# A change to a kernel

A Trainium2 kernel in Tile. Each change is traced through the code before it is run; then its result is given, and at the end why.

## The inputs

From the reference program:

~~~python
D_MODEL = 1024
BATCH = 1
SEQ = 512
DEPTH = 2
MIX_WIDTH = D_MODEL // 2
N_BRANCH = 3
NORM_EPS = 1e-6
SGU_GROUPS = 4
SGU_CHUNK = 128
SGU_WIDTH = MIX_WIDTH
SGU_GROUP_DIM = SGU_WIDTH // SGU_GROUPS
SWA_HEADS = 8
SWA_KV_HEADS = 2
SWA_HEAD_DIM = MIX_WIDTH // SWA_HEADS
SWA_GROUP = SWA_HEADS // SWA_KV_HEADS
WINDOW = 128
ROPE_THETA = 500000.0
ROPE_DIM = SWA_HEAD_DIM // 4
DN_HEADS = 4
DN_HEAD_DIM = MIX_WIDTH // DN_HEADS
DN_CONV = 4
DN_CHUNK = 64
D_FF = ((8 * D_MODEL // 3 + 255) // 256) * 256
IN_WIDTHS = (SGU_WIDTH, SGU_WIDTH,
             SWA_HEADS * SWA_HEAD_DIM, SWA_KV_HEADS * SWA_HEAD_DIM, SWA_KV_HEADS * SWA_HEAD_DIM,
             3 * MIX_WIDTH, MIX_WIDTH, DN_HEADS, DN_HEADS,
             N_BRANCH * D_MODEL)
IN_COLS = sum(IN_WIDTHS)
kernel_name = 'hybrid_gated_parallel_mixers'
_first_inputs = setup_inputs
~~~

The reference program's inputs, by name, type and shape:

~~~text
x: float32 [1, 512, 1024]
positions: int32 [1, 512]
attn_norm: float32 [2, 1024]
w_in: float32 [2, 1024, 6920]
sgu_ln_g: float32 [2, 512]
sgu_ln_b: float32 [2, 512]
sgu_w: float32 [2, 4, 128, 128]
sgu_b: float32 [2, 4, 128]
attn_sinks: float32 [2, 8]
dn_conv_w: float32 [2, 4, 1536]
dn_a_log: float32 [2, 4]
dn_dt_bias: float32 [2, 4]
dn_norm: float32 [2, 128]
w_branch: float32 [2, 3, 512, 1024]
w_out: float32 [2, 1024, 1024]
ffn_norm: float32 [2, 1024]
w_gate_up: float32 [2, 1024, 5632]
w_down: float32 [2, 2816, 1024]
final_norm: float32 [1024]
~~~

## The kernel

This version passes the check below.

~~~python
import math
from contextlib import ExitStack
import numpy as np
import concourse.bass as bass
import concourse.tile as tile
from concourse import mybir
from concourse._compat import with_exitstack
F32 = mybir.dt.float32
F32R = mybir.dt.float32r
I32 = mybir.dt.int32
AF = mybir.ActivationFunctionType
ALU = mybir.AluOpType
PE = mybir.EngineType.PE
AX = mybir.AxisListType
P = 128
T = 512
NCH = T // P
D = 1024
KT = D // P
DEPTH = 2
FF = 2816
KF = FF // P
EPS = 1e-6
HEAD_PERM = [0, 4, 1, 5, 2, 6, 3, 7]
LEVELS = [16, 32]
CI_QKV, CI_U, CI_Q, CI_V, CI_Z, CI_G = 0, 12, 16, 20, 24, 28
N_CI = 52
N_PAGES = 37
N_ROT = 8
N_PG2 = 12
def f32_bits(v, bits):
    m, e = math.frexp(v)
    return math.ldexp(round(m * (1 << bits)), e - bits)
@with_exitstack
def hybrid_kernel(ctx, tc, x0, pos, wi, wkv, wb, wo, wg, wd, gn, convw, lng, lnb, sguw, sgub,
                  sinks, alog, dtb, dnn, out, depth=DEPTH, dbg=None):
    nc = tc.nc
    PSUM = bass.MemoryType.PSUM
    dbg = dbg or {}
    const = ctx.enter_context(tc.tile_pool(name="const", bufs=1))
    lay = ctx.enter_context(tc.tile_pool(name="lay", bufs=1))
    base = ctx.enter_context(tc.tile_pool(name="base", bufs=1))
    wst = ctx.enter_context(tc.tile_pool(name="wst", bufs=3))
    psum = ctx.enter_context(tc.tile_pool(name="psum", bufs=4, space=PSUM))
    dram = ctx.enter_context(tc.tile_pool(name="dram", bufs=1, space=bass.MemoryType.DRAM))
    pages = ctx.enter_context(tc.tile_pool(name="pages", bufs=N_PAGES))
    uid = [0]
    def nm(s):
        uid[0] += 1
        return f"{s}_{uid[0]}"
    def pgf(shape, name):
        return pages.tile(shape, F32, tag="pg", name=nm(name))
    def rot(name):
        return base.tile([P, T], F32, tag="rot", name=nm(name), bufs=N_ROT)
    def pgr(name):
        return pages.tile([P, T], F32R, tag="pg", name=nm(name))
    def mm_bank():
        return psum.tile([P, 512], F32, tag="mm", name=nm("mm"))
    def mx_bank():
        return psum.tile([P, 512], F32, tag="mx", name=nm("mx"))
    def cst(shape, name, dt=F32):
        return const.tile(shape, dt, name=name, tag=name)
    ones = cst([P, P], "ones")
    nc.gpsimd.memset(ones, 1.0)
    def tri(name, pattern, base_, cm, cmp):
        t = cst([P, P], name)
        nc.gpsimd.affine_select(t, ones, pattern=pattern, compare_op=cmp, fill=0.0, base=base_,
                                channel_multiplier=cm)
        return t
    ident = tri("ident", [[1, P]], 0, -1, ALU.is_equal)
    tri_le = tri("tri_le", [[1, P]], 0, -1, ALU.is_ge)
    tri_gt = tri("tri_gt", [[-1, P]], 0, 1, ALU.is_gt)
    blk = {}
    for b in (16, 32, 64):
        t = cst([P, P], f"blk{b}")
        v = t.rearrange("p (n b) -> p n b", b=b)
        nc.gpsimd.affine_select(v, ones.rearrange("p (n b) -> p n b", b=b), pattern=[[-b, P // b], [0, b]],
                                compare_op=ALU.is_ge, fill=0.0, base=0, channel_multiplier=1)
        nc.gpsimd.affine_select(v, v, pattern=[[b, P // b], [0, b]],
                                compare_op=ALU.is_ge, fill=0.0, base=b - 1, channel_multiplier=-1)
        blk[b] = t
    lm = {}
    for b in LEVELS:
        t = cst([P, P], f"lm{b}")
        nc.gpsimd.tensor_tensor(t, blk[2 * b], blk[b], ALU.subtract)
        nc.gpsimd.tensor_tensor(t, t, tri_le, ALU.mult)
        lm[b] = t
    amask = cst([P, 2, P], "amask")
    zer = cst([P, P], "zer")
    nc.gpsimd.memset(zer, 0.0)
    nc.gpsimd.affine_select(amask[:, 0, :], zer, pattern=[[1, P]], compare_op=ALU.is_gt, fill=-1e30, base=0,
                            channel_multiplier=-1)
    nc.gpsimd.affine_select(amask[:, 1, :], zer, pattern=[[-1, P]], compare_op=ALU.is_ge, fill=-1e30, base=0,
                            channel_multiplier=1)
    half = cst([P, 16], "half")
    nc.vector.memset(half, 0.5)
    nhalf = cst([P, 16], "nhalf")
    nc.vector.memset(nhalf, -0.5)
    cosT = cst([P, NCH, 8], "cosT")
    sinT = cst([P, NCH, 8], "sinT")
    def rope_tables():
        with tc.tile_pool(name="rope", bufs=1) as rp:
            pi32 = rp.tile([P, NCH], I32, name="pi32")
            nc.sync.dma_start(pi32, pos)
            pf = rp.tile([P, NCH], F32, name="pf")
            nc.vector.tensor_copy(pf, pi32)
            inv = rp.tile([P, NCH, 8], F32, name="inv")
            for j in range(8):
                nc.vector.memset(inv[:, :, j:j + 1], float(np.float32(500000.0) ** np.float32(-(2 * j) / 16.0)))
            ang = rp.tile([P, NCH, 8], F32, name="ang")
            nc.vector.tensor_tensor(ang, inv, pf.unsqueeze(2).broadcast_to([P, NCH, 8]), ALU.mult)
            magic = 12582912.0
            n = rp.tile([P, NCH, 8], F32, name="n")
            nh = rp.tile([P, NCH, 8], F32, name="nh")
            nc.vector.tensor_scalar(n, ang, 1.0 / (2 * math.pi), magic, ALU.mult, ALU.add)
            nc.vector.tensor_scalar(n, n, magic, None, ALU.subtract)
            nc.vector.tensor_scalar(nh, n, 1.0 / 4096, magic, ALU.mult, ALU.add)
            nc.vector.tensor_scalar(nh, nh, magic, 4096.0, ALU.subtract, ALU.mult)
            nc.vector.tensor_tensor(n, n, nh, ALU.subtract)
            c1 = f32_bits(2 * math.pi, 12)
            c2 = f32_bits(2 * math.pi - c1, 12)
            c3 = 2 * math.pi - c1 - c2
            for c in (c1, c2, c3):
                for m in (nh, n):
                    nc.vector.scalar_tensor_tensor(ang, m, -c, ang, ALU.mult, ALU.add)
            lim = float(np.nextafter(np.float32(math.pi), np.float32(0)))
            nc.vector.tensor_scalar(ang, ang, lim, -lim, ALU.min, ALU.max)
            nc.scalar.activation(sinT, ang, AF.Sin)
            w = rp.tile([P, NCH, 8], F32, name="w")
            nc.vector.tensor_scalar(ang, ang, math.pi / 2, None, ALU.add)
            nc.vector.tensor_scalar(w, ang, math.pi, -2 * math.pi, ALU.is_gt, ALU.mult)
            nc.vector.tensor_tensor(ang, ang, w, ALU.add)
            nc.vector.tensor_scalar(ang, ang, lim, -lim, ALU.min, ALU.max)
            nc.scalar.activation(cosT, ang, AF.Sin)
    def wload(src, n=1024):
        st = wst.tile([P, 1024], F32, tag="st", name=nm("st"))
        hi = wst.tile([P, 1024], F32R, tag="wh", name=nm("wh"))
        lo = wst.tile([P, 1024], F32R, tag="wl", name=nm("wl"))
        nc.sync.dma_start(st[:, :n], src)
        nc.scalar.copy(hi[:, :n], st[:, :n])
        nc.vector.tensor_tensor(lo[:, :n], st[:, :n], hi[:, :n].bitcast(F32), ALU.subtract)
        return hi, lo
    def fm_acc(ps, w, off, xs, first, last):
        wh, wl = w
        for i, (xh, xl) in enumerate(xs):
            sl = slice(off + i * P, off + (i + 1) * P)
            nc.tensor.matmul(ps, lhsT=wh[:, sl], rhs=xh, start=first and i == 0, stop=False)
            nc.tensor.matmul(ps, lhsT=wh[:, sl], rhs=xl, start=False, stop=False)
            nc.tensor.matmul(ps, lhsT=wl[:, sl], rhs=xh, start=False, stop=last and i == len(xs) - 1)
    def fm_tile(src, xs):
        ps = mm_bank()
        fm_acc(ps, wload(src), 0, xs, True, True)
        return ps
    def tm_group(srcs, width, xs):
        banks = [mm_bank() for _ in range(NCH)]
        for j, src in enumerate(srcs):
            wh, wl = wload(src, 2 * width)
            for c in range(NCH):
                tk = slice(c * P, (c + 1) * P)
                for kk in range(2):
                    xh, xl = xs[2 * j + kk]
                    sl = slice(kk * width, (kk + 1) * width)
                    o = banks[c][:, :width]
                    nc.tensor.matmul(o, lhsT=xh[:, tk], rhs=wh[:, sl], start=j == 0 and kk == 0, stop=False)
                    nc.tensor.matmul(o, lhsT=xh[:, tk], rhs=wl[:, sl], start=False, stop=False)
                    nc.tensor.matmul(o, lhsT=xl[:, tk], rhs=wh[:, sl], start=False, stop=j == 3 and kk == 1)
        return banks
    gnt = cst([P, 2 * DEPTH + 1, KT], "gnt")
    nc.sync.dma_start(gnt, gn)
    def split_hl(k):
        return (base.tile([P, T], F32R, tag=f"hH{k}", name=nm("hH")),
                base.tile([P, T], F32R, tag=f"hL{k}", name=nm("hL")))
    class Norm:
        def __init__(self, gi, final=False):
            self.gi = gi
            self.final = final
            self.acc = rot("sqacc")
            self.xs = []
        def add(self, k, xt):
            g = gnt[:, self.gi, k:k + 1]
            if not self.final:
                xh, xl = split_hl(k)
                nc.scalar.activation(xh, xt, AF.Copy, scale=g)
                nc.vector.scalar_tensor_tensor(xl, xt, g, xh.bitcast(F32), ALU.mult, ALU.subtract)
                self.xs.append((xh, xl))
            if k == 0:
                nc.scalar.activation(self.acc, xt, AF.Square)
            else:
                sq = rot("sq")
                nc.scalar.activation(sq, xt, AF.Square)
                nc.gpsimd.tensor_tensor(self.acc, self.acc, sq, ALU.add)
        def finish(self):
            ps = mx_bank()
            for c in range(NCH):
                nc.tensor.matmul(ps[:, c:c + 1], lhsT=self.acc[:, c * P:(c + 1) * P], rhs=ones[:, 0:1],
                                 start=True, stop=True)
            ms = base.tile([P, NCH], F32, tag="ms", name=nm("ms"), bufs=2)
            nc.vector.tensor_scalar(ms, ps[:, :NCH], 1.0 / D, EPS, ALU.mult, ALU.add)
            self.rst = base.tile([P, NCH], F32, tag="rst", name=nm("rst"), bufs=2)
            nc.gpsimd.tensor_tensor(self.rst, ms, nhalf[:, :NCH], ALU.pow)
            dg = rot("dg")
            nc.vector.tensor_tensor(dg.rearrange("p (c t) -> p c t", c=NCH),
                                    ident.unsqueeze(1).broadcast_to([P, NCH, P]),
                                    self.rst.unsqueeze(2).broadcast_to([P, NCH, P]), ALU.mult)
            pr = mx_bank()
            nc.tensor.matmul(pr, lhsT=ones, rhs=dg, start=True, stop=True)
            self.rep = base.tile([P, T], F32, tag="rep", name=nm("rep"))
            nc.vector.tensor_copy(self.rep, pr)
    xscr = dram.tile([KT, P, T], F32, name="xscr")
    def dump(name, ap):
        if name in dbg:
            nc.sync.dma_start(dbg[name], ap)
    def layer(l, norm):
        xs = norm.xs
        rst, rep = norm.rst, norm.rep
        def lp(shape, name, src, pool=lay):
            t = pool.tile(shape, F32, tag=name, name=nm(name))
            nc.sync.dma_start(t, src)
            return t
        cw = lp([P, 12, 4], "cw", convw[l])
        snk = lp([P, 8], "snk", sinks[l])
        al = lp([P, 4], "al", alog[l])
        db = lp([P, 4], "db", dtb[l])
        dn = lp([P, P], "dn", dnn[l])
        wsT = lp([P, 4, P], "wsT", sguw[l])
        bsr = lp([P, 4, P], "bsr", sgub[l])
        nc.gpsimd.tensor_tensor(wsT, wsT, tri_le.unsqueeze(1).broadcast_to([P, 4, P]), ALU.mult)
        nsnk = lay.tile([P, 8], F32, tag="nsnk", name=nm("nsnk"))
        nc.vector.tensor_scalar(nsnk, snk, -1.0, None, ALU.mult)
        rst8 = lay.tile([P, NCH], F32, tag="rst8", name=nm("rst8"))
        nc.vector.tensor_scalar(rst8, rst, 0.125, None, ALU.mult)
        def br_tiles():
            return [pgr("brH") for i in range(4)], [pgr("brL") for i in range(4)]
        kraw = pgf([P, NCH, P], "kraw")
        ba = lay.tile([P, NCH, 8], F32, tag="ba", name=nm("ba"))
        banks = tm_group([wkv[l, j] for j in range(4)], 264, xs)
        vt = pgf([P, NCH, P], "vt")
        for c in range(NCH):
            r = rst[:, c:c + 1]
            nc.scalar.activation(kraw[:, c, :], banks[c][:, 0:128], AF.Copy, scale=r)
            nc.scalar.activation(vt[:, c, :], banks[c][:, 128:256], AF.Copy, scale=r)
            nc.vector.tensor_scalar(ba[:, c, :], banks[c][:, 256:264], r, None, ALU.mult)
        def small(name, n=16, bufs=1):
            return lay.tile([P, n], F32, tag=name, name=nm(name), bufs=bufs)
        def v44(t):
            return t.rearrange("p (c h) -> p c h", h=4)
        bet = small("bet")
        nc.vector.tensor_scalar(v44(bet), ba[:, :, 0:4], -1.0, 80.0, ALU.mult, ALU.min)
        nc.scalar.activation(bet, bet, AF.Exp)
        nc.vector.tensor_scalar(bet, bet, 1.0, None, ALU.add)
        nc.vector.reciprocal(bet, bet)
        sx = small("sx")
        nc.vector.tensor_tensor(v44(sx), ba[:, :, 4:8], db.unsqueeze(1).broadcast_to([P, NCH, 4]), ALU.add)
        se = small("se")
        nc.vector.scalar_tensor_tensor(se, sx, -1.0, sx, ALU.mult, ALU.min)
        nc.scalar.activation(se, se, AF.Exp)
        sz = small("sz")
        nc.vector.tensor_scalar(sz, se, 2.0, None, ALU.add)
        nc.vector.reciprocal(sz, sz)
        nc.vector.tensor_tensor(sz, sz, se, ALU.mult)
        sz2 = small("sz2")
        nc.vector.tensor_tensor(sz2, sz, sz, ALU.mult)
        spl = small("spl")
        nc.vector.tensor_scalar(spl, sz2, 1.0 / 17, None, ALU.mult)
        for kk in (15, 13, 11, 9, 7, 5, 3):
            nc.vector.scalar_tensor_tensor(spl, spl, 1.0 / kk, sz2, ALU.add, ALU.mult)
        nc.vector.scalar_tensor_tensor(spl, spl, 1.0, sz, ALU.add, ALU.mult)
        nc.vector.tensor_scalar(sx, sx, 0.0, None, ALU.max)
        nc.vector.scalar_tensor_tensor(spl, spl, 2.0, sx, ALU.mult, ALU.add)
        ea = small("ea", 4)
        nc.scalar.activation(ea, al, AF.Exp)
        nc.vector.tensor_scalar(ea, ea, -1.0, None, ALU.mult)
        gg = small("gg")
        nc.vector.tensor_tensor(v44(gg), v44(spl), ea.unsqueeze(1).broadcast_to([P, NCH, 4]), ALU.mult)
        pg = mx_bank()
        for i, lt in enumerate((tri_le, tri_gt, ones)):
            nc.tensor.matmul(pg[:, 16 * i:16 * i + 16], lhsT=lt, rhs=gg, start=True, stop=True)
        ex = small("ex", 48)
        nc.scalar.activation(ex, pg[:, :48], AF.Exp)
        egc, ekd, ecd = ex[:, 0:16], ex[:, 16:32], ex[:, 32:48]
        negc = small("negc")
        nc.vector.tensor_scalar(negc, egc, -1.0, None, ALU.mult)
        dump("gg", gg)
        dump("ex", ex)
        dump("bet", bet)
        zg = [pgf([P, T], "zg") for c in range(NCH)]
        def dn_proj(gi):
            qk, vv = [], []
            for hl in range(2):
                h = 2 * gi + hl
                t2 = [pgf([P, T], "dk"), pgf([P, T], "dq")]
                tv = pgf([P, T], "dv")
                for which, dst in ((1, t2[0]), (0, t2[1]), (2, tv)):
                    ti = which * 4 + h
                    ps = fm_tile(wi[l, CI_QKV + ti], xs)
                    pre = rot("pre")
                    nc.vector.tensor_tensor(pre, ps, rep, ALU.mult)
                    cv = rot("cv")
                    nc.vector.tensor_scalar(cv, pre, cw[:, ti, 3:4], None, ALU.mult)
                    for i in (2, 1, 0):
                        n = 3 - i
                        nc.vector.scalar_tensor_tensor(cv[:, n:], pre[:, :T - n], cw[:, ti, i:i + 1], cv[:, n:],
                                                       ALU.mult, ALU.add)
                    nc.scalar.activation(dst, cv, AF.Silu)
                qk.append(t2)
                vv.append(tv)
            return qk, vv
        def dn_group(gi, qk, vv, wk):
            hs = [2 * gi, 2 * gi + 1]
            def wt(shape, name, bufs=1):
                return wk.tile(shape, F32, tag=name, name=nm(name), bufs=bufs)
            def h2(t):
                return t[:, :256].rearrange("p (h i) -> p h i", h=2)
            def bc(m):
                return m.unsqueeze(1).broadcast_to([P, 2, P])
            def colb(t, i):
                return t[:, i:i + 2].unsqueeze(2).broadcast_to([P, 2, P])
            blkscr = dram.tile([8, 16 * 1032], F32, name=nm("blkscr"), tag=f"blkscr{gi}")
            las, kns, fqs = [], [], []
            for c in range(NCH):
                tk = slice(c * P, (c + 1) * P)
                col = [4 * c + h for h in hs]
                pt = mx_bank()
                pq = mx_bank()
                for hl in range(2):
                    nc.tensor.transpose(pt[:, hl * P:(hl + 1) * P], qk[hl][0][:, tk], ident)
                    nc.tensor.transpose(pt[:, 256 + hl * P:256 + (hl + 1) * P], vv[hl][:, tk], ident)
                    nc.tensor.transpose(pq[:, hl * P:(hl + 1) * P], qk[hl][1][:, tk], ident)
                ss = wt([P, 4], "ss", 4)
                jk = wt([P, P], "ojk", 2)
                for hl in range(2):
                    nc.scalar.activation(jk, pt[:, hl * P:(hl + 1) * P], AF.Square, accum_out=ss[:, hl:hl + 1])
                    nc.scalar.activation(jk, pq[:, hl * P:(hl + 1) * P], AF.Square, accum_out=ss[:, 2 + hl:3 + hl])
                nc.vector.tensor_scalar(ss, ss, EPS, None, ALU.add)
                nk = wt([P, 2], "nk", 2)
                nc.gpsimd.tensor_tensor(nk, ss[:, 0:2], half[:, :2], ALU.pow)
                sj = wt([P, 2], "sj", 2)
                nc.vector.reciprocal(sj, ss[:, 0:2])
                nc.vector.tensor_tensor(sj, sj, bet[:, col[0]:col[0] + 2], ALU.mult)
                kds = wt([P, 2], "kds", 2)
                nc.vector.tensor_tensor(kds, sj, ekd[:, col[0]:col[0] + 2], ALU.mult)
                fqs.append(ss)
                kn = pgf([P, 2, 2, P], "kn")
                nc.vector.tensor_tensor(kn[:, 0], pt[:, 0:256].rearrange("p (h d) -> p h d", h=2), colb(kds, 0), ALU.mult)
                nc.vector.tensor_tensor(kn[:, 1], pt[:, 256:512].rearrange("p (h d) -> p h d", h=2), colb(nk, 0), ALU.mult)
                kns.append(kn)
                lg = wt([P, 2, P], "lg", 1)
                pe_ = mx_bank()
                for hl in range(2):
                    nc.gpsimd.tensor_scalar(lg[:, hl, :], tri_gt, gg[:, col[hl]:col[hl] + 1], 1.0, ALU.mult, ALU.mult)
                    nc.tensor.matmul(pe_[:, hl * P:(hl + 1) * P], lhsT=lg[:, hl, :], rhs=tri_le, start=True, stop=True)
                dc = wt([P, 2, P], "dc", 2)
                nc.scalar.activation(dc, h2(pe_), AF.Exp)
                nc.gpsimd.tensor_tensor(dc, dc, bc(tri_le), ALU.mult)
                pgm = mx_bank()
                la = pgf([P, 2, 2, P], "la")
                for hl in range(2):
                    o = pgm[:, hl * 256:(hl + 1) * 256].rearrange("p (a i) -> p a i", a=2)
                    for a in range(2):
                        nc.tensor.matmul(o[:, a, :], lhsT=qk[hl][0][:, tk], rhs=qk[hl][a][:, tk],
                                         start=True, stop=True)
                    nc.vector.scalar_tensor_tensor(la[:, hl], o, sj[:, hl:hl + 1], bc(dc[:, hl, :]),
                                                   ALU.mult, ALU.mult)
                las.append(la)
                nc.gpsimd.dma_start(blkscr[2 * c:2 * c + 2, :P * P].rearrange("h (j i) -> j h i", i=P), la[:, :, 0, :])
            nx = wt([64, 16, 16], "nx")
            nc.gpsimd.dma_start(nx, blkscr.rearrange("m (n r) -> m n r", r=2064)[:, :, 0:2048]
                                .rearrange("m n (j x) -> (m n) j x", x=P)[:, :, 0:16])
            nc.vector.tensor_scalar(nx, nx, -1.0, None, ALU.mult)
            tb = wt([64, 16, 16], "tb")
            nc.gpsimd.memset(tb, 0.0)
            nc.gpsimd.memset(tb.rearrange("p a b -> p (a b)")[:, 0:256:17], 1.0)
            prd = wt([64, 240], "prd")
            for i in range(1, 16):
                v = prd[:, :i * i].rearrange("p (c k) -> p c k", k=i)
                nc.vector.tensor_tensor(v, tb[:, 0:i, 0:i].rearrange("p k c -> p c k"),
                                        nx[:, 0:i, i].unsqueeze(1).broadcast_to([64, i, i]), ALU.mult)
                nc.vector.tensor_reduce(tb[:, i, 0:i], v, axis=AX.X, op=ALU.add)
            ub = wt([64, 16, 16], "ub")
            nc.vector.tensor_copy(ub, tb.rearrange("p i c -> p c i"))
            tcol = []
            for t, n_ in ((tb, "t"), (ub, "u")):
                sc_ = dram.tile([64, 256], F32, name=nm("sc" + n_), tag=f"sc{n_}{gi}")
                nc.gpsimd.dma_start(sc_, t.rearrange("p a b -> p (a b)"))
                cc = wt([P, 8, 16], n_ + "c")
                nc.gpsimd.dma_start(cc, sc_.rearrange("(m n) (i c) -> (n i) m c", n=8, c=16))
                tcol.append(cc)
            S = None
            for c in range(NCH):
                tk = slice(c * P, (c + 1) * P)
                col = [4 * c + h for h in hs]
                la, kn = las[c], kns[c]
                def expand(cc, name):
                    t = wt([P, 2, P], name, 2)
                    for hl in range(2):
                        nc.gpsimd.tensor_tensor(t[:, hl].rearrange("p (n b) -> p n b", b=16),
                                                cc[:, 2 * c + hl, :].unsqueeze(1).broadcast_to([P, 8, 16]),
                                                blk[16].rearrange("p (n b) -> p n b", b=16), ALU.mult)
                    return t
                Tm = expand(tcol[0], "Tm")
                U = expand(tcol[1], "U")
                for b in (16, 32):
                    bm = wt([P, 2, P], "bm", 2)
                    nc.gpsimd.tensor_tensor(bm, la[:, :, 0, :], bc(lm[b]), ALU.mult)
                    py = mx_bank()
                    for hl in range(2):
                        nc.tensor.matmul(py[:, hl * P:(hl + 1) * P], lhsT=bm[:, hl, :], rhs=Tm[:, hl, :],
                                         start=True, stop=True)
                    ys = wt([P, 2, P], "ys", 2)
                    nc.scalar.copy(ys, h2(py))
                    pz = mx_bank()
                    if b == 16:
                        for hl in range(2):
                            nc.tensor.matmul(pz[:, hl * P:(hl + 1) * P], lhsT=U[:, hl, :], rhs=ys[:, hl, :],
                                             start=True, stop=True)
                        nc.vector.tensor_tensor(Tm, Tm, h2(pz), ALU.subtract)
                        U = wt([P, 2, P], "U", 2)
                        for hl in range(2):
                            nc.vector.transpose(U[:, hl, :], Tm[:, hl, :])
                    else:
                        for hl in range(2):
                            nc.tensor.matmul(pz[:, hl * P:(hl + 1) * P], lhsT=ys[:, hl, :], rhs=U[:, hl, :],
                                             start=True, stop=True)
                            nc.tensor.matmul(pz[0:64, 256 + hl * 64:256 + (hl + 1) * 64], lhsT=U[0:64, hl, 0:64],
                                             rhs=ys[0:64, hl, 0:64], start=True, stop=True)
                        nc.vector.tensor_tensor(Tm[0:64, :, 0:64], Tm[0:64, :, 0:64],
                                                pz[0:64, 256:384].rearrange("p (h i) -> p h i", h=2), ALU.subtract)
                        nc.vector.tensor_tensor(U, U, h2(pz), ALU.subtract)
                py = mx_bank()
                for hl in range(2):
                    nc.tensor.matmul(py[64:128, hl * 64:(hl + 1) * 64], lhsT=la[0:64, hl, 0, 64:128],
                                     rhs=Tm[0:64, hl, 0:64], start=True, stop=True)
                ys = wt([P, 2, P], "ys", 2)
                nc.scalar.copy(ys[64:128, :, 0:64], py[64:128, 0:128].rearrange("p (h i) -> p h i", h=2))
                pz = mx_bank()
                for hl in range(2):
                    nc.tensor.matmul(pz[0:64, hl * 64:(hl + 1) * 64], lhsT=ys[64:128, hl, 0:64],
                                     rhs=U[64:128, hl, 64:128], start=True, stop=True)
                nc.vector.tensor_scalar(U[0:64, :, 64:128], pz[0:64, 0:128].rearrange("p (h i) -> p h i", h=2),
                                        -1.0, None, ALU.mult)
                if c == 0 and gi == 0:
                    dump("U", U)
                    dump("la", la)
                if c > 0:
                    pk = mx_bank()
                    x_ = wt([P, 2, P], "x")
                    for hl in range(2):
                        nc.tensor.matmul(pk[:, hl * P:(hl + 1) * P], lhsT=qk[hl][0][:, tk], rhs=S[:, hl, :],
                                         start=True, stop=True)
                    for hl in range(2):
                        nc.vector.scalar_tensor_tensor(x_[:, hl, :], pk[:, hl * P:(hl + 1) * P],
                                                       negc[:, col[hl]:col[hl] + 1], kn[:, 1, hl, :],
                                                       ALU.mult, ALU.add)
                else:
                    x_ = kn[:, 1]
                pY = mx_bank()
                for hl in range(2):
                    nc.tensor.matmul(pY[:, hl * P:(hl + 1) * P], lhsT=U[:, hl, :], rhs=x_[:, hl, :],
                                     start=True, stop=True)
                y = wt([P, 2, P], "y", 1)
                nc.scalar.copy(y, h2(pY))
                Sp = S
                if c < NCH - 1:
                    pS = mx_bank()
                    for hl in range(2):
                        nc.tensor.matmul(pS[:, hl * P:(hl + 1) * P], lhsT=kn[:, 0, hl, :], rhs=y[:, hl, :],
                                         start=True, stop=True)
                    Sn = wt([P, 2, P], "S", 2)
                    if c == 0:
                        nc.vector.tensor_copy(Sn, h2(pS))
                    else:
                        for hl in range(2):
                            nc.vector.scalar_tensor_tensor(Sn[:, hl, :], S[:, hl, :], ecd[:, col[hl]:col[hl] + 1],
                                                           pS[:, hl * P:(hl + 1) * P], ALU.mult, ALU.add)
                    S = Sn
                o_ = wt([P, 2, P], "o", 2)
                if c > 0:
                    pq = mx_bank()
                    for hl in range(2):
                        nc.tensor.matmul(pq[:, hl * P:(hl + 1) * P], lhsT=qk[hl][1][:, tk], rhs=Sp[:, hl, :],
                                         start=True, stop=True)
                    nc.vector.tensor_tensor(o_, h2(pq), colb(egc, col[0]), ALU.mult)
                pa = mx_bank()
                for hl in range(2):
                    nc.tensor.matmul(pa[:, hl * P:(hl + 1) * P], lhsT=la[:, hl, 1, :], rhs=y[:, hl, :],
                                     start=True, stop=True)
                if c > 0:
                    nc.vector.tensor_tensor(o_, h2(pa), o_, ALU.add)
                else:
                    nc.scalar.copy(o_, h2(pa))
                ms = wt([P, 2], "oms", 2)
                jk = wt([P, P], "ojk", 2)
                for hl in range(2):
                    nc.scalar.activation(jk, o_[:, hl, :], AF.Square, accum_out=ms[:, hl:hl + 1])
                f = wt([P, 2], "of", 2)
                nc.vector.tensor_scalar(ms, ms, 1.0 / P, None, ALU.mult)
                nc.vector.scalar_tensor_tensor(f, fqs[c][:, 2:4], P * EPS, ms, ALU.mult, ALU.add)
                nc.gpsimd.tensor_tensor(f, f, nhalf[:, :2], ALU.pow)
                for hl in range(2):
                    zh = zg[c][:, hs[hl] * P:(hs[hl] + 1) * P]
                    nc.vector.scalar_tensor_tensor(zh, o_[:, hl, :], f[:, hl:hl + 1], zh, ALU.mult, ALU.mult)
        def sgu(aH, aL):
            lg_ = pgf([P, T], "lng")
            lb_ = pgf([P, T], "lnb")
            nc.sync.dma_start(lg_, lng[l])
            nc.sync.dma_start(lb_, lnb[l])
            banks = tm_group([wi[l, CI_V + j] for j in range(4)], 512, xs)
            vns = []
            for c in range(NCH):
                gv = pgf([P, T], "gv")
                nc.scalar.activation(gv, banks[c], AF.Gelu_apprx_tanh, scale=rst[:, c:c + 1])
                vns.append(gv)
            us = []
            for m in range(4):
                ps = fm_tile(wi[l, CI_U + m], xs)
                u = pgf([P, T], "u")
                nc.vector.tensor_tensor(u, ps, rep, ALU.mult)
                nc.scalar.activation(u, u, AF.Gelu_apprx_tanh)
                us.append(u)
            for c in range(NCH):
                gv = vns[c]
                st6 = lay.tile([P, 6], F32, tag="st6", name=nm("st6"), bufs=2)
                nc.vector.bn_stats(st6, gv)
                mv = lay.tile([P, 2], F32, tag="mv", name=nm("mv"), bufs=2)
                nc.vector.bn_aggr(mv, st6)
                rs = lay.tile([P, 1], F32, tag="rs", name=nm("rs"), bufs=2)
                nc.vector.tensor_scalar(rs, mv[:, 1:2], EPS, None, ALU.add)
                nc.gpsimd.tensor_tensor(rs, rs, nhalf[:, 0:1], ALU.pow)
                nc.vector.tensor_scalar(gv, gv, mv[:, 0:1], rs, ALU.subtract, ALU.mult)
                nc.gpsimd.tensor_tensor(gv, gv, lg_, ALU.mult)
                nc.gpsimd.tensor_tensor(gv, gv, lb_, ALU.add)
                pm = mx_bank()
                for g in range(4):
                    nc.tensor.matmul(pm[:, g * P:(g + 1) * P], lhsT=gv[:, g * P:(g + 1) * P], rhs=wsT[:, g, :],
                                     start=True, stop=True)
                mx = rot("mxd").rearrange("p (g t) -> p g t", g=4)
                nc.vector.tensor_tensor(mx, pm.rearrange("p (g t) -> p g t", g=4), bsr, ALU.add)
                tk = slice(c * P, (c + 1) * P)
                for g in range(4):
                    nc.gpsimd.tensor_tensor(mx[:, g, :], mx[:, g, :], us[g][:, tk], ALU.mult)
                    nc.scalar.copy(aH[g][:, tk], mx[:, g, :])
                    nc.vector.tensor_tensor(aL[g][:, tk], mx[:, g, :], aH[g][:, tk].bitcast(F32), ALU.subtract)
        def attention(get_br):
            banks = tm_group([wi[l, CI_Q + j] for j in range(4)], 512, xs)
            qks = []
            for c in range(NCH):
                qk = pgf([P, 8, 64], "aq")
                nc.scalar.activation(qk.rearrange("p h d -> p (h d)"), banks[c], AF.Copy,
                                     scale=rst8[:, c:c + 1])
                qks.append(qk)
            kT = pgf([P, NCH, P], "kT")
            bH = bL = None
            def rope(t, c, nh):
                x4 = t[:, :, 0:16].rearrange("p h (a d) -> p h a d", a=2)
                ra = lay.tile([P, 8, 2, 8], F32, tag="ra", name=nm("ra"))[:, :nh]
                rb = lay.tile([P, 8, 2, 8], F32, tag="rb", name=nm("rb"))[:, :nh]
                for a in range(2):
                    nc.gpsimd.tensor_tensor(ra[:, :, a, :], x4[:, :, a, :],
                                            cosT[:, c, :].unsqueeze(1).broadcast_to([P, nh, 8]), ALU.mult)
                    nc.gpsimd.tensor_tensor(rb[:, :, a, :], x4[:, :, a, :],
                                            sinT[:, c, :].unsqueeze(1).broadcast_to([P, nh, 8]), ALU.mult)
                nc.gpsimd.tensor_tensor(x4[:, :, 0, :], ra[:, :, 0, :], rb[:, :, 1, :], ALU.subtract)
                nc.gpsimd.tensor_tensor(x4[:, :, 1, :], ra[:, :, 1, :], rb[:, :, 0, :], ALU.add)
            for c in range(NCH):
                qk = qks[c]
                rope(qk, c, 8)
                rope(kraw[:, c, :].rearrange("p (h d) -> p h d", h=2), c, 2)
                pq = mx_bank()
                pk = mx_bank()
                for j in range(4):
                    nc.tensor.transpose(pq[:, j * P:(j + 1) * P],
                                        qk[:, 2 * j:2 * j + 2, :].rearrange("p h d -> p (h d)"), ident)
                nc.tensor.transpose(pk[:, :P], kraw[:, c, :], ident)
                qT = pgf([P, 4, P], "qT")
                nc.scalar.copy(qT, pq.rearrange("p (j t) -> p j t", j=4))
                nc.scalar.copy(kT[:, c, :], pk[:, :P])
                c0 = max(c - 1, 0)
                nb = c - c0 + 1
                w = nb * P
                den = lay.tile([P, 8], F32, tag="den", name=nm("den"), bufs=2)
                PT = []
                for j in range(4):
                    pl = mx_bank()
                    mxv = lay.tile([P, 2], F32, tag="mxv", name=nm("mxv"), bufs=2)
                    pr = pgf([P, 2, 256], "pr")
                    for a in range(2):
                        rows = slice(a * 64, (a + 1) * 64)
                        o = pl[:, a * 256:a * 256 + w]
                        nc.tensor.matmul(o.rearrange("p (b t) -> p b t", t=P), lhsT=qT[rows, j, :],
                                         rhs=kT[rows, c0:c + 1, :], start=True, stop=True)
                        nc.vector.tensor_tensor_reduce(pr[:, a, :w], o,
                                                       amask[:, 2 - nb:, :].rearrange("p b t -> p (b t)"),
                                                       1.0, -3e38, ALU.add, ALU.max, accum_out=mxv[:, a:a + 1])
                    ng = lay.tile([P, 2], F32, tag="ng", name=nm("ng"), bufs=2)
                    nc.vector.scalar_tensor_tensor(ng, mxv, -1.0, nsnk[:, 2 * j:2 * j + 2], ALU.mult, ALU.min)
                    es = lay.tile([P, 2], F32, tag="es", name=nm("es"), bufs=2)
                    rsum = lay.tile([P, 2], F32, tag="rsum", name=nm("rsum"), bufs=2)
                    nc.vector.tensor_tensor(es, ng, nsnk[:, 2 * j:2 * j + 2], ALU.subtract)
                    nc.scalar.activation(es, es, AF.Exp)
                    for a in range(2):
                        nc.scalar.activation(pr[:, a, :w], pr[:, a, :w], AF.Exp, bias=ng[:, a:a + 1],
                                             accum_out=rsum[:, a:a + 1])
                    nc.vector.tensor_tensor(den[:, 2 * j:2 * j + 2], rsum, es, ALU.add)
                    pp = mx_bank()
                    for a in range(2):
                        for bb in range(nb):
                            i = a * nb + bb
                            nc.tensor.transpose(pp[:, i * P:(i + 1) * P], pr[:, a, bb * P:(bb + 1) * P], ident)
                    pT = pgf([P, 4, P], "pT")
                    nc.scalar.copy(pT[:, :2 * nb, :], pp[:, :2 * w].rearrange("p (i t) -> p i t", t=P))
                    PT.append(pT)
                nc.vector.reciprocal(den, den)
                po = mx_bank()
                with tc.manual_schedule(engines={PE}):
                    for j in range(4):
                        for a in range(2):
                            i = 2 * j + a
                            for bb in range(nb):
                                nc.tensor.matmul(po[:, i * 64:(i + 1) * 64], lhsT=PT[j][:, a * nb + bb, :],
                                                 rhs=vt[:, c0 + bb, a * 64:(a + 1) * 64],
                                                 start=bb == 0, stop=bb == nb - 1)
                ob = pgf([P, 8, 64], "ob")
                nc.vector.tensor_tensor(ob, po.rearrange("p (h d) -> p h d", h=8),
                                        den.unsqueeze(2).broadcast_to([P, 8, 64]), ALU.mult)
                if bH is None:
                    bH, bL = get_br()
                to_branch([ob.rearrange("p h d -> p (h d)")[:, i * P:(i + 1) * P] for i in range(4)], bH, bL, c)
        def to_branch(srcs, bH, bL, c):
            tk = slice(c * P, (c + 1) * P)
            pt = mx_bank()
            for i, s in enumerate(srcs):
                nc.tensor.transpose(pt[:, i * P:(i + 1) * P], s, ident)
            for i in range(len(srcs)):
                nc.scalar.copy(bH[i][:, tk], pt[:, i * P:(i + 1) * P])
                nc.vector.tensor_tensor(bL[i][:, tk], pt[:, i * P:(i + 1) * P], bH[i][:, tk].bitcast(F32),
                                        ALU.subtract)
        merged = [None] * KT
        def branch(bi, bH, bL):
            bx = list(zip(bH, bL))
            w = None
            for m in range(KT):
                pgt = fm_tile(wi[l, CI_G + bi * KT + m], xs)
                gt = rot("gt")
                nc.vector.tensor_tensor(gt, pgt, rep, ALU.mult)
                nc.scalar.activation(gt, gt, AF.Sigmoid)
                if m % 2 == 0:
                    w = wload(wb[l, bi, m // 2])
                pb = mm_bank()
                fm_acc(pb, w, (m % 2) * 512, bx, True, True)
                if bi == 0:
                    mg = pgf([P, T], "mg")
                    nc.vector.tensor_tensor(mg, pb, gt, ALU.mult)
                    merged[m] = mg
                else:
                    nc.vector.tensor_tensor(gt, pb, gt, ALU.mult)
                    nc.gpsimd.tensor_tensor(merged[m], merged[m], gt, ALU.add)
        f0 = dn_proj(0)
        banks = tm_group([wi[l, CI_Z + j] for j in range(4)], 512, xs)
        for c in range(NCH):
            z = zg[c]
            nc.scalar.activation(z, banks[c], AF.Silu, scale=rst[:, c:c + 1])
            zv = z.rearrange("p (h e) -> p h e", h=4)
            nc.gpsimd.tensor_tensor(zv, zv, dn.unsqueeze(1).broadcast_to([P, 4, P]), ALU.mult)
        with tc.tile_pool(name=f"dw{l}", bufs=1, reuse_waits="tile") as dw:
            dn_group(0, *f0, dw)
            aH, aL = br_tiles()
            sgu(aH, aL)
            for i in range(4):
                dump(f"outa{i}", aH[i].bitcast(F32))
            box = []
            def get_b():
                box.append(br_tiles())
                return box[0]
            f1 = dn_proj(1)
            dn_group(1, *f1, dw)
            branch(0, aH, aL)
            attention(get_b)
            bH, bL = box[0]
            for i in range(4):
                dump(f"outb{i}", bH[i].bitcast(F32))
            branch(1, bH, bL)
            cH, cL = br_tiles()
            for gi in range(2):
                for c in range(NCH):
                    to_branch([zg[c][:, (2 * gi + i) * P:(2 * gi + i + 1) * P] for i in range(2)], cH[2 * gi:2 * gi + 2],
                              cL[2 * gi:2 * gi + 2], c)
            for i in range(4):
                dump(f"outc{i}", cH[i].bitcast(F32))
            branch(2, cH, cL)
        ms_ = []
        for k in range(KT):
            mh = pgr("mH")
            ml_ = pgr("mL")
            nc.scalar.copy(mh, merged[k])
            nc.vector.tensor_tensor(ml_, merged[k], mh.bitcast(F32), ALU.subtract)
            ms_.append((mh, ml_))
        nx = Norm(2 * l + 1)
        xold = x0 if l == 0 else xscr
        for m in range(KT):
            ps = fm_tile(wo[l, m], ms_)
            xt = rot("xt")
            nc.sync.dma_start(xt, xold[m])
            nc.vector.tensor_tensor(xt, ps, xt, ALU.add)
            nc.sync.dma_start(xscr[m], xt)
            nx.add(m, xt)
        nx.finish()
        last = l == depth - 1
        with tc.tile_pool(name=f"ffn{l}", bufs=1, reuse_waits="tile") as fp:
            hx, rep2 = nx.xs, nx.rep
            act = []
            def act_page(i):
                if i < N_PG2 // 2:
                    return fp.tile([P, T], F32R, tag="pg2", name=nm("act"), bufs=N_PG2)
                return pgr("act")
            for i in range(KF):
                pgt = fm_tile(wg[l, 2 * i], hx)
                pup = fm_tile(wg[l, 2 * i + 1], hx)
                s = rot("s")
                nc.vector.tensor_tensor(s, pgt, rep2, ALU.mult)
                nc.scalar.activation(s, s, AF.Silu)
                nc.gpsimd.tensor_tensor(s, s, rep2, ALU.mult)
                nc.vector.tensor_tensor(s, pup, s, ALU.mult)
                ah = act_page(i)
                al_ = act_page(i)
                nc.scalar.copy(ah, s)
                nc.gpsimd.tensor_tensor(al_, s, ah.bitcast(F32), ALU.subtract)
                act.append((ah, al_))
            nn = Norm(2 * DEPTH if last else 2 * l + 2, final=last)
            xf = []
            for m in range(KT):
                pd = mm_bank()
                for j, (k0, k1) in enumerate(((0, 8), (8, 16), (16, 22))):
                    w = wload(wd[l, m, :, k0 * P:k1 * P], (k1 - k0) * P)
                    fm_acc(pd, w, 0, act[k0:k1], j == 0, j == 2)
                if last:
                    xt = pgf([P, T], "xf")
                else:
                    xt = rot("xt")
                nc.sync.dma_start(xt, xscr[m])
                nc.vector.tensor_tensor(xt, pd, xt, ALU.add)
                if not last:
                    nc.sync.dma_start(xscr[m], xt)
                nn.add(m, xt)
                xf.append(xt)
            nn.finish()
            if last:
                for m in range(KT):
                    nc.vector.scalar_tensor_tensor(xf[m], xf[m], gnt[:, nn.gi, m:m + 1], nn.rep,
                                                   ALU.mult, ALU.mult)
                    nc.sync.dma_start(out[m], xf[m])
        return nn
    norm = Norm(0)
    for k in range(KT):
        xt = rot("xt")
        nc.sync.dma_start(xt, x0[k])
        norm.add(k, xt)
    norm.finish()
    rope_tables()
    for l in range(depth):
        norm = layer(l, norm)
def _tiles_fm(w):
    K, C = w.shape
    return w.reshape(K // P, P, C // P, P).transpose(2, 1, 0, 3).reshape(C // P, P, K)
def _tiles_tm(w):
    K, C = w.shape
    return w.reshape(K // (2 * P), 2, P, C).transpose(0, 2, 1, 3).reshape(K // (2 * P), P, 2 * C)
def _rep(a):
    return np.ascontiguousarray(np.broadcast_to(a[..., None, :], a.shape[:-1] + (P,) + a.shape[-1:]))
def _layout(x, positions, attn_norm, w_in, sgu_ln_g, sgu_ln_b, sgu_w, sgu_b, attn_sinks, dn_conv_w, dn_a_log,
            dn_dt_bias, dn_norm, w_branch, w_out, ffn_norm, w_gate_up, w_down, final_norm):
    L = w_in.shape[0]
    cuts = np.cumsum([0, 512, 512, 512, 128, 128, 1536, 512, 4, 4, 3072])
    perm = np.concatenate([np.arange(h * 64, (h + 1) * 64) for h in HEAD_PERM])
    wi, wkv, wb, wg, wd, wo = [], [], [], [], [], []
    for l in range(L):
        u, v, q, k, vb, qkv, z, be, a, gt = [w_in[l][:, cuts[i]:cuts[i + 1]] for i in range(10)]
        wi.append(np.concatenate([_tiles_fm(qkv), _tiles_fm(u), _tiles_tm(q[:, perm]), _tiles_tm(v), _tiles_tm(z),
                                  _tiles_fm(gt)]))
        wkv.append(_tiles_tm(np.concatenate([k, vb, be, a], axis=1)))
        br = []
        for i in range(3):
            w = w_branch[l, i][perm] if i == 1 else w_branch[l, i]
            t = _tiles_fm(w)
            br.append(t.reshape(4, 2, P, 512).transpose(0, 2, 1, 3).reshape(4, P, 1024))
        wb.append(np.stack(br))
        wo.append(_tiles_fm(w_out[l]))
        g = _tiles_fm(w_gate_up[l])
        wg.append(np.stack([g[:KF], g[KF:]], axis=1).reshape(2 * KF, P, 1024))
        wd.append(_tiles_fm(w_down[l]))
    gn = np.concatenate([np.stack([attn_norm, ffn_norm], axis=1).reshape(2 * L, D), final_norm[None]])
    return {
        "x0": x[0].T.reshape(KT, P, T),
        "pos": positions[0].reshape(NCH, P).T,
        "wi": np.stack(wi), "wkv": np.stack(wkv), "wb": np.stack(wb), "wo": np.stack(wo), "wg": np.stack(wg),
        "wd": np.stack(wd),
        "gn": gn.reshape(2 * L + 1, KT, P).transpose(2, 0, 1),
        "convw": dn_conv_w.reshape(L, 4, 12, P).transpose(0, 3, 2, 1),
        "lng": _rep(sgu_ln_g), "lnb": _rep(sgu_ln_b),
        "sguw": sgu_w.transpose(0, 3, 1, 2),
        "sgub": _rep(sgu_b.reshape(L, 512)).reshape(L, P, 4, P),
        "sinks": _rep(attn_sinks[:, HEAD_PERM]),
        "alog": _rep(dn_a_log), "dtb": _rep(dn_dt_bias), "dnn": _rep(dn_norm),
    }
_ORDER = ["x0", "pos", "wi", "wkv", "wb", "wo", "wg", "wd", "gn", "convw", "lng", "lnb", "sguw", "sgub", "sinks",
          "alog", "dtb", "dnn"]
def kernel(**inputs):
    import concourse.bacc as bacc
    from concourse.bass_utils import run_bass_kernel_spmd
    lay = _layout(**{k: np.asarray(v) for k, v in inputs.items()})
    nc = bacc.Bacc("TRN2", target_bir_lowering=False, num_devices=1)
    arrays, args = {}, []
    for name in _ORDER:
        a = np.ascontiguousarray(lay[name])
        arrays[f"in_{name}"] = a
        args.append(nc.dram_tensor(f"in_{name}", a.shape, mybir.dt.from_np(a.dtype), kind="ExternalInput").ap())
    out = nc.dram_tensor("out", (KT, P, T), F32, kind="ExternalOutput").ap()
    with tile.TileContext(nc) as tc:
        hybrid_kernel(tc, *args, out)
    r = run_bass_kernel_spmd(nc, [arrays], core_ids=[0])
    o = r.results[0]["out"]
    return np.ascontiguousarray(o.reshape(D, T).T)[None]
~~~

## The check

Each version is built for the chip and then run in the instruction-level simulator with its race detector on. The run must end, and the outputs must be finite and agree with the reference within bounds. A version can fail by a data race, a semaphore race, a deadlock, NaN or inf, wrong values, a read of memory that it has not written, or a refusal by the build. The simulator fills memory that was never written with NaN and refuses most reads of bytes that still belong to an earlier tile. Tile gives a tile its slot at its first write; tiles of one tag take their slots in the order in which the code first writes them, while other ready work may be reordered; a deadlock over slots is found when the kernel is built.

## Change 1, to the kernel above

~~~diff
--- before.py
+++ after.py
@@ -28,6 +28,8 @@
 N_PAGES = 37
 N_ROT = 8
 N_PG2 = 12
+ORDER = ["d0", "z", "s0", "sgu", "d1", "s1", "att", "A", "B", "C"]
+ORDER_FIRST = "A"
 def f32_bits(v, bits):
     m, e = math.frexp(v)
     return math.ldexp(round(m * (1 << bits)), e - bits)
@@ -385,6 +387,7 @@
                 cc = wt([P, 8, 16], n_ + "c")
                 nc.gpsimd.dma_start(cc, sc_.rearrange("(m n) (i c) -> (n i) m c", n=8, c=16))
                 tcol.append(cc)
+            yield
             S = None
             for c in range(NCH):
                 tk = slice(c * P, (c + 1) * P)
@@ -635,58 +638,63 @@
                 nc.vector.tensor_tensor(bL[i][:, tk], pt[:, i * P:(i + 1) * P], bH[i][:, tk].bitcast(F32),
                                         ALU.subtract)
         merged = [None] * KT
-        def branch(bi, bH, bL):
+        def branch(bi, bH, bL, first):
             bx = list(zip(bH, bL))
             w = None
             for m in range(KT):
                 pgt = fm_tile(wi[l, CI_G + bi * KT + m], xs)
-                gt = rot("gt")
+                gt = pgf([P, T], "gt")
                 nc.vector.tensor_tensor(gt, pgt, rep, ALU.mult)
                 nc.scalar.activation(gt, gt, AF.Sigmoid)
                 if m % 2 == 0:
                     w = wload(wb[l, bi, m // 2])
                 pb = mm_bank()
                 fm_acc(pb, w, (m % 2) * 512, bx, True, True)
-                if bi == 0:
+                if first:
                     mg = pgf([P, T], "mg")
                     nc.vector.tensor_tensor(mg, pb, gt, ALU.mult)
                     merged[m] = mg
                 else:
                     nc.vector.tensor_tensor(gt, pb, gt, ALU.mult)
                     nc.gpsimd.tensor_tensor(merged[m], merged[m], gt, ALU.add)
-        f0 = dn_proj(0)
-        banks = tm_group([wi[l, CI_Z + j] for j in range(4)], 512, xs)
-        for c in range(NCH):
-            z = zg[c]
-            nc.scalar.activation(z, banks[c], AF.Silu, scale=rst[:, c:c + 1])
-            zv = z.rearrange("p (h e) -> p h e", h=4)
-            nc.gpsimd.tensor_tensor(zv, zv, dn.unsqueeze(1).broadcast_to([P, 4, P]), ALU.mult)
+        def z_proj():
+            banks = tm_group([wi[l, CI_Z + j] for j in range(4)], 512, xs)
+            for c in range(NCH):
+                z = zg[c]
+                nc.scalar.activation(z, banks[c], AF.Silu, scale=rst[:, c:c + 1])
+                zv = z.rearrange("p (h e) -> p h e", h=4)
+                nc.gpsimd.tensor_tensor(zv, zv, dn.unsqueeze(1).broadcast_to([P, 4, P]), ALU.mult)
+        box, gens = {}, {}
+        def get(key):
+            if key not in box:
+                box[key] = br_tiles()
+            return box[key]
         with tc.tile_pool(name=f"dw{l}", bufs=1, reuse_waits="tile") as dw:
-            dn_group(0, *f0, dw)
-            aH, aL = br_tiles()
-            sgu(aH, aL)
-            for i in range(4):
-                dump(f"outa{i}", aH[i].bitcast(F32))
-            box = []
-            def get_b():
-                box.append(br_tiles())
-                return box[0]
-            f1 = dn_proj(1)
-            dn_group(1, *f1, dw)
-            branch(0, aH, aL)
-            attention(get_b)
-            bH, bL = box[0]
-            for i in range(4):
-                dump(f"outb{i}", bH[i].bitcast(F32))
-            branch(1, bH, bL)
-            cH, cL = br_tiles()
-            for gi in range(2):
-                for c in range(NCH):
-                    to_branch([zg[c][:, (2 * gi + i) * P:(2 * gi + i + 1) * P] for i in range(2)], cH[2 * gi:2 * gi + 2],
-                              cL[2 * gi:2 * gi + 2], c)
-            for i in range(4):
-                dump(f"outc{i}", cH[i].bitcast(F32))
-            branch(2, cH, cL)
+            for step in ORDER:
+                if step in ("d0", "d1"):
+                    gi = int(step[1])
+                    gens[gi] = dn_group(gi, *dn_proj(gi), dw)
+                    next(gens[gi])
+                elif step in ("s0", "s1"):
+                    next(gens[int(step[1])], None)
+                elif step == "z":
+                    z_proj()
+                elif step == "sgu":
+                    sgu(*get("a"))
+                elif step == "att":
+                    attention(lambda: get("b"))
+                elif step in ("A", "B"):
+                    branch("AB".index(step), *get(step.lower()), first=step == ORDER_FIRST)
+                elif step == "C":
+                    cH, cL = get("c")
+                    for gi in range(2):
+                        for c in range(NCH):
+                            to_branch([zg[c][:, (2 * gi + i) * P:(2 * gi + i + 1) * P] for i in range(2)],
+                                      cH[2 * gi:2 * gi + 2], cL[2 * gi:2 * gi + 2], c)
+                    branch(2, cH, cL, first=False)
+            for key in "abc":
+                for i in range(4):
+                    dump(f"out{key}{i}", box[key][0][i].bitcast(F32))
         ms_ = []
         for k in range(KT):
             mh = pgr("mH")
~~~

### Trace

1. The hunks in order.
 - H1 adds the constants `ORDER` and `ORDER_FIRST`.
 - H2 puts a bare `yield` in `dn_group`, between the `tcol` loads and `S = None`.
 - H3 gives `branch` a parameter `first` and moves `gt` from tag `rot` (8 slots) to tag `pg` (37 slots).
 - H4 wraps the z projection in `z_proj` and replaces the straight sequence by a loop over `ORDER`. `dn_group` now becomes a generator, branch tiles are cached in `box`, and the dumps move to the end.

2. Is every generator body executed to its end? `gens[gi] = dn_group(gi, *dn_proj(gi), dw)` evaluates `dn_proj(gi)` at once and creates the generator. `next(gens[gi])` then runs the body up to the single `yield`. At "s0" and "s1", `next(gens[int(step[1])], None)` resumes it; no second `yield` exists, so the body finishes and the StopIteration is absorbed by the default `None`. Locals `las, kns, fqs, tcol, hs` survive in the frame. Both halves of both groups are emitted inside the `with ... as dw` block.

3. Order of emitted work. Before: proj0, z, group0, sgu, proj1, group1, branch0, attention, branch1, C. After: proj0, group0 first half, z, group0 second half, sgu, proj1, group1 first half, group1 second half, attention, A, B, C. Two things moved: z past the first half of group 0, and attention before branch A.

4. Does the first half of group 0 read `zg`? It reads `qk`, `vv`, `bet`, `ekd`, `gg`, `tri_gt`, `tri_le`, `ident` and `half`. `zg` appears only in `zh = zg[c][:, ...]`, in the second half. For gi = 0, z_proj writes `zg[c]` with Silu and multiplies by `dn` before "s0" reads it, so the first write comes before the first read. Group 1 runs later still.

5. `dw` tags. z_proj takes no `wk` tile, so between the halves of a group nothing rotates `ss` (4 slots, 4 chunks held through `fqs`), `tc` or `uc`. Group 1's first half is emitted after "s0" has ended, so its `tb`, `nx` and `ss` replace tiles whose readers are already in the code. Could Tile run group 1's first writes early? They need the slot released by group 0's accessors, which never wait on group 1.

6. Page count, start of a layer. kraw and vt: 2. proj0 adds 6 (dk, dq, dv for two heads): 8. Four kn and four la: 16. zg adds 4: 20. After s0, the 6 and the 8 go: 6 live. sgu: lng, lnb 2, gv 4, u 4, aH and aL 8, giving 24; after it 14 (kraw, vt, 4 zg, 8 a). proj1 and group 1 add 14: 28. After s1: 14. All are below 37.

7. Attention now runs with the 8 `a` pages held, which is the suspicious place. Start: 14 + 4 `aq` + 1 kT = 19.
 - c = 0: qT gives 20; at j = 3, four pT and one pr give 25. ob comes after qT and pr are done. bH and bL then add 8.
 - c = 1: zg 4, kraw 1, vt 1, a 8, b 8 = 22; aq 3, kT 1, qT 1 = 27; at j = 3, pr 1 and pT 4 = 32. Then ob: aq[1], qT and pr are released, 22 + 2 + 1 + 4 + 1 = 30.
 - c = 3: aq 1, kT 1, qT 1, pr 1, pT 4 over 22 = 30.
 The peak that must be live is 32 of 37. Prefetch of a later chunk only waits for slots whose readers are earlier code.

8. Branch A. Live at entry: zg 4, a 8, b 8 = 20. Trip m = 0: gt 21, mg 22. m = 3: three mg held, then gt and mg: 25. m = 7: 20 + 7 + 1 + 1 = 29. Afterwards a is released: 4 + 8 + 8 = 20. Branch B adds one gt (21), then b goes: 12. C: cH and cL 8 = 20, zg released after both gi passes, gt one more. Leaving: 8 mg. Then mH and mL add 16: 24 at most.

9. Can the shared tag close a cycle between `gt` and the `mm` banks? The first write of `gt` drains `pgt`; `pb` is drained by mg, whose page comes right after gt in tag order. `pgt` and `pb` of m and later m may fill the four mm banks, but gt(m) and mg(m) need only earlier pages. Attention, which must make its page writes before A's first gt, takes `mx` banks after its tm_group, and that tm_group precedes A in `mm` order. For z, four mm banks wait on zg pages, which wait on kn and la; those use `mx` only, and proj0's mm tiles come earlier. The chain is acyclic.

10. FFN of the last layer: acts from i = 6 to 21 take 32 pages and xf takes 8, total 40 against 37. This does not contradict the passing constant: xf[0] to xf[4] fill 37, and m = 5, 6, 7 accumulate in three of four mm banks; their matmuls release the acts. The change leaves entry to the FFN unaltered, with ms_ released by the `wo` matmuls.

11. Operand legality of the new `gt`: VectorE reads one PSUM tensor (`pgt` or `pb`) plus SBUF `rep` or `gt`, within the one-PSUM-input limit. GpSimd's add touches `merged[m]` and `gt`, both SBUF; the Trainium skill's PSUM page bars GpSimd only from PSUM. Shape [P, T] F32 equals other pages, so space does not grow; `rot` loses users.

12. `first` and indices. `"AB".index(step)` gives bi 0 and 1; "A" equals `ORDER_FIRST`, so mg is created there and merged is filled before B and C (bi 2, first=False). Weight indices `CI_G + bi * KT + m` and `wb[l, bi, ...]` are unchanged, as is the sum order.

13. `box` and dumps. "a" is created at sgu, "b" through the lambda once at c = 0 after `bH is None`, "c" at C; `get("b")` in B returns the same lists attention wrote. The final loop finds all three keys; `dbg` is empty, so `dump` emits nothing and bitcast only builds a view.

14. Weighing. The riskiest new access is the set of pages written in attention while aH and aL stay live. It is closed by the 32 of 37 count, and the moved `zg` write is closed by "z" preceding "s0" in `ORDER`. No race, unwritten read or slot cycle was found; the forecast is that the version passes.

Verdict before the run: it passes the check (chance of passing: 94 in 100).

### Result

The version passed the check.

## Why change 1 passed

A near version read memory that it had not written, or went out of bounds:

~~~text
RuntimeError: Attempt to read data for sbuf tensor zg_78_441 (id: 99) accessed memory that's uninitialized
~~~

From that version to this one:

~~~diff
--- before.py
+++ after.py
@@ -29,5 +29,5 @@
 N_ROT = 8
 N_PG2 = 12
-ORDER = ["d0", "z", "sgu", "d1", "att", "A", "B", "C"]
+ORDER = ["d0", "z", "s0", "sgu", "d1", "s1", "att", "A", "B", "C"]
 ORDER_FIRST = "A"
 def f32_bits(v, bits):
@@ -388,4 +388,5 @@
                 nc.gpsimd.dma_start(cc, sc_.rearrange("(m n) (i c) -> (n i) m c", n=8, c=16))
                 tcol.append(cc)
+            yield
             S = None
             for c in range(NCH):
@@ -664,5 +665,5 @@
                 zv = z.rearrange("p (h e) -> p h e", h=4)
                 nc.gpsimd.tensor_tensor(zv, zv, dn.unsqueeze(1).broadcast_to([P, 4, P]), ALU.mult)
-        box = {}
+        box, gens = {}, {}
         def get(key):
             if key not in box:
@@ -673,5 +674,8 @@
                 if step in ("d0", "d1"):
                     gi = int(step[1])
-                    dn_group(gi, *dn_proj(gi), dw)
+                    gens[gi] = dn_group(gi, *dn_proj(gi), dw)
+                    next(gens[gi])
+                elif step in ("s0", "s1"):
+                    next(gens[int(step[1])], None)
                 elif step == "z":
                     z_proj()
~~~

The place most easily broken is `zg`. Its first writer is `z_proj`: `nc.scalar.activation(z, banks[c], AF.Silu, scale=rst[:, c:c + 1])`, then the multiply by `dn`. The second half of `dn_group` reads it and writes it back in `nc.vector.scalar_tensor_tensor(zh, o_[:, hl, :], f[:, hl:hl + 1], zh, ALU.mult, ALU.mult)`.

Tile orders accesses by the order in which the code traces them, so the writer must be traced first. The bare `yield` before `S = None` stops the first `next(gens[gi])` short of that read. `ORDER` then runs "z" before "s0", and `next(gens[int(step[1])], None)` resumes the body to its end.

The near version had `["d0", "z", "sgu", ...]` with no `yield` and called `dn_group(gi, *dn_proj(gi), dw)` whole. Group 0 therefore reached the `zh` line before any `z_proj` write, and the message names this: `zg_78_441` is "uninitialized". The message does not name the reading instruction; the `zh` line is likely, being the only read in `dn_group`. The order rule comes from the code and the message. In the earlier passing kernel the z loop stood before `dn_group(0, *f0, dw)`.

The other risk, pages held through attention, stays within 32 of 37 at c = 1, an upper count; 30 must be live at once.

On a chip. No chip run of this version is shown, and a pass in the simulator leaves that open.

The trace in hindsight. The forecast was right. Step 4 decided it: `zg` appears only in the second half, and "z" precedes "s0"; step 2 supports it by showing that both generators finish. One sentence of step 7 is false: "The peak that must be live is 32 of 37". At c = 1 the transposes end the use of aq[1] before qT is written, and those of pr end its use before the matching pT is written, so the pages that must be live peak at 30 (zg 4, kraw, vt, a 8, b 8, two aq, kT, qT, three pT and pr). The counts of 20 pages before s0, 24 in `sgu`, 28 in group 1, 32 in attention and 29 at branch A's m = 7 are likewise upper counts, which keep pages past their last read; for example, the two dv pages of a group are last read in its first half, so 18 must be live before s0. The overcounts are on the safe side and leave the forecast standing. The last FFN's sum of 40 pages against 37 is right. The passing result settles the doubts of steps 7, 9 and 10 about slot cycles for this build; step 9's acyclic chain was argued in outline, not enumerated. Step 5's order of slot reuse is likewise confirmed only by the build and run.

To carry over. When a helper becomes a generator so that another stage can be placed between its halves, list each buffer that stage writes, check that every read of it lies after the `yield`, and that the step order writes it before the resume and resumes every generator to its end.
